# A change to a kernel

A Trainium2 kernel in Tile. Each change is traced through the code before it is run; then its result is given, and at the end why.

## The inputs

From the reference program:

~~~python
D_MODEL = 1024
BATCH = 1
SEQ = 256
DEPTH = 1
SSD_INNER = D_MODEL
SSD_HEAD_DIM = 64
SSD_HEADS = SSD_INNER // SSD_HEAD_DIM
SSD_GROUPS = 4
SSD_STATE = 128
SSD_CHUNK = 128
SSD_CONV = 4
SSD_BC = SSD_GROUPS * SSD_STATE
SSD_CONV_CH = SSD_INNER + 2 * SSD_BC
DT_MIN = 0.001
DT_MAX = 0.1
ATT_HEAD_DIM = 64
ATT_HEADS = D_MODEL // 128
ATT_INNER = ATT_HEADS * ATT_HEAD_DIM
Q_BLOCK = 128
N_GROUPS = 4
EXPERTS_PER_GROUP = 4
N_EXPERTS = N_GROUPS * EXPERTS_PER_GROUP
TOP_K = 2
EXPERT_FF = D_MODEL // 2
IN_SIZES = (SSD_INNER, SSD_CONV_CH, SSD_HEADS, ATT_INNER, ATT_INNER, ATT_INNER, ATT_HEADS, D_MODEL, D_MODEL)
N_IN = sum(IN_SIZES)
N_MOD = 6
DEEPNORM_ALPHA = (2 * DEPTH) ** 0.25
DEEPNORM_BETA = (8 * DEPTH) ** -0.25
LN_EPS = 1e-5
MLA_HEADS = 8
MLA_Q_RANK = 384
MLA_KV_RANK = 256
MLA_NOPE_DIM = 128
MLA_ROPE_DIM = 64
MLA_V_DIM = D_MODEL // MLA_HEADS
ROPE_THETA = 10000.0
DIL_GROUPS = ((128, 1), (512, 4), (2048, 16))
DIL_HEADS = 8
REL_BUCKETS = 32
def setup_inputs(seed=0):
    out = dict(first_inputs(seed))
    for name, value in second_inputs(seed + 1).items():
        if name != "x":
            out[name + "_2"] = value
    return out
def setup_inputs(seed=0):
    import zlib
    import numpy as np
    out = dict(_drawn_inputs(seed))
    spreads = {}
    factors = {'b_mod': 4.32,
     'conv_b': 6.065,
     'd_skip': 4.253,
     'ssd_norm_w': 5.117,
     'b_router_group': 6.068,
     'b_router_expert': 8.0,
     'b_ada_2': 4.324,
     'g_norm_mix_2': 8.0,
     'g_q_lat_2': 8.0,
     'g_kv_lat_2': 8.0,
     'rel_bias_2': 2.836,
     'g_norm_ffn_2': 7.043,
     'g_final_2': 2.773}
    for name, (base, spread) in spreads.items():
        noise = np.random.default_rng([zlib.crc32(name.encode()), seed]).standard_normal(out[name].shape)
        drawn = base * np.exp(spread * noise) if base else spread * noise
        out[name] = __import__('jax').numpy.asarray(drawn.astype(out[name].dtype))
    for name, factor in factors.items():
        out[name] = (out[name] * factor).astype(out[name].dtype)
    return out
~~~

## The kernel

This version passes the check below. Parts that the changes do not touch are left out, as marked.

~~~python
import math
from collections import deque
from contextlib import ExitStack
import numpy as np
import concourse.bass as bass
import concourse.tile as tile
from concourse import mybir
F32 = mybir.dt.float32
BF = mybir.dt.bfloat16
F32R = mybir.dt.float32r
I32 = mybir.dt.int32
AF = mybir.ActivationFunctionType
# ... lines 13 to 70 left out
    "norms": lambda i: columns(i["ssd_norm_w"], i["ln1_g"], i["ln1_b"], i["ln2_g"], i["ln2_b"], i["g_norm_mix_2"],
                               i["g_norm_ffn_2"], i["g_final_2"], i["g_q_lat_2"], i["g_kv_lat_2"]),
    "wr": lambda i: row_blocks(i["w_router_group"][0], i["w_router_expert"][0]),
    "wr2": lambda i: row_blocks(i["w_router_2"][0]),
    "b_ada_2": lambda i: columns(i["b_ada_2"]),
    "rel": lambda i: np.concatenate([i["rel_bias_2"], np.zeros((96, 24), np.float32)], 0),
}
ORDER = ("cond", "ident", "b_mod", "wdf", "rowb", "conv", "uincl", "uexcl", "mqk", "msl", "norms", "wr", "wr2", "b_ada_2", "rel",
         "band0", "band1", "pair16", "iota", "low", "diff", "freq", "perm")
WIDTH = {"cond": 16, "wdf": 192, "rowb": 76, "b_mod": 48, "conv": 80, "norms": 69, "wr": 160, "wr2": 128, "b_ada_2": 48,
         "rel": 24} | {k: v.shape[1] for k, v in host_consts().items()}
CONST_AT = {}
_at = 0
for _k in ORDER:
    CONST_AT[_k] = (_at, _at + WIDTH[_k])
    _at += WIDTH[_k]
def host_arrays(inputs):
    parts = host_consts()
    parts.update({k: f(inputs) for k, f in SMALL.items()})
    pos = inputs["positions_2"].reshape(256)
    kinds = [pos.reshape(256 // d, d).T.ravel() for d in (1, 4, 16)]
    keys = np.concatenate([np.concatenate([np.broadcast_to(np.roll(k, -8 * j), (32, 256)) for j in range(4)], 0)
                           for k in kinds], 1)
    queries = np.broadcast_to(np.concatenate(kinds)[None, :], (128, 768))
    return {"consts": np.ascontiguousarray(np.concatenate([parts[k] for k in ORDER], 1)),
            "pos": np.ascontiguousarray(np.concatenate([keys, queries, pos.reshape(2, 128).T], 1))}
def shaped(ap, shape):
    if len(shape) == 1:
        return ap
    names = "abcd"[:len(shape)]
    return ap.rearrange(f"p ({' '.join(names)}) -> p {' '.join(names)}", **{k: s for k, s in zip(names, shape)})
class Arena:
    def __init__(self, kernel, ap, n, plan):
        self.k, self.n, self.plan = kernel, n, plan
        self.at = {i: ap[:, i * U:(i + 1) * U] for i in range(n)}
        self.freed = {i: -1 for i in range(n)}
        self.event = 0
        self.stream, self.next, self.ready, self.lent = [], 0, deque(), []
        self.log = {"acts": [0], "cap": [n], "used": {}, "order": [], "reclaimed": -1}
        if plan is not None:
            self.stream = plan["order"]
            self.room = np.array(plan["cap"]) - np.array(plan["acts"])
    def extend(self, ap, n):
        for i in range(n):
            self.at[self.n + i] = ap[:, i * U:(i + 1) * U]
            self.freed[self.n + i] = self.event
        self.n += n
        self.tick(0)
    def lend(self, ap, n):
        for i in range(n):
            self.at["lent", i] = ap[:, i * U:(i + 1) * U]
            self.lent.append(("lent", i))
        if self.plan is not None:
            self.pump()
    def reclaim(self):
        self.log["reclaimed"] = self.event
        self.lent = []
    def tick(self, acts):
        self.event += 1
        self.log["acts"].append(self.log["acts"][-1] + acts)
        self.log["cap"].append(self.n)
        if self.plan is not None:
            self.pump()
    def pump(self):
        while self.next < len(self.stream):
            end = self.plan["used"][self.next]
            if self.lent and self.event < end <= self.plan["reclaimed"]:
                self.issue(end, self.lent.pop(0))
            elif self.event < end and self.room[self.event:end].min() >= 1:
                self.issue(end)
            else:
                return
    def issue(self, end, u=None):
        label = self.stream[self.next]
        src, a, b = self.k.source(*label)
        self.next += 1
        if u is None:
            u = self.pick()
            if self.plan is not None:
                self.room[self.event:end] -= 1
# ... lines 151 to 156 stand in the diff
        assert self.freed, "out of on-chip memory"
        u = min(self.freed, key=lambda i: (self.freed[i], i))
        del self.freed[u]
        return u
    def weights(self, *label):
        i = len(self.log["order"])
        self.log["order"].append(label)
        if self.plan is None:
            self.stream.append(label)
        if not self.ready:
            self.issue(self.event)
        got, u, t = self.ready.popleft()
        assert got == label, (got, label)
        return (u, i), t
    def used(self, w):
        u, i = w
        if isinstance(u, tuple):
            self.lent.append(u)
        else:
            self.freed[u] = self.event + 1
        self.log["used"][i] = self.event + 1
        self.tick(0)
    def take(self):
        u = self.pick()
        self.tick(1)
        return u
    def give(self, *us):
        for u in us:
            for w in u if isinstance(u, (list, tuple)) else (u,):
                self.freed[w] = self.event + 1
                self.tick(-1)
    def v(self, u, *shape, off=0):
        n = int(np.prod(shape))
        assert off + n <= U
        return shaped(self.at[u][:, off:off + n], shape)
class Kernel:
    def __init__(self, tc, I, out, dbg=None, plan=None):
        self.tc, self.nc, self.I, self.out, self.plan = tc, tc.nc, I, out, plan
        self.dbg = dbg or {}
        self.flip = 0
        self.waiting, self.side = deque(), deque()
    def banks(self, **n):
        if self.psum is not None:
            self.psum.close()
        self.psum = ExitStack()
        self.pspool = self.psum.enter_context(self.tc.tile_pool(name="psum", bufs=1, space=PSUM))
        self.nbanks = n
    def ps(self, tag="B"):
        return self.pspool.tile([128, 512], F32, tag=tag, name="ps" + tag, bufs=self.nbanks[tag])
    def tmp(self, n=512, dtype=F32, tag=None):
        return self.tmpp.tile([128, n], dtype, tag=tag or f"t{n}", name="tmp")
    def mm(self, out, lhsT, rhs, start, stop):
        self.nc.tensor.matmul(out, lhsT, rhs, start=start, stop=stop, skip_group_check=True)
    def tp(self, out, in_):
        n = in_.shape[0]
        self.nc.tensor.transpose(out, in_, self.ident[:n, :n])
    def copy(self, out, in_):
        self.flip ^= 1
        if self.flip:
            self.nc.vector.tensor_copy(out, in_)
        else:
            self.nc.scalar.activation(out, in_, AF.Copy)
    def affine(self, out, in_, scale, bias):
        self.flip ^= 1
        if self.flip:
            return self.nc.vector.tensor_scalar(out, in_, scale, bias, op0=OP.mult, op1=OP.add)
        return self.nc.scalar.activation(out, in_, AF.Identity, bias=bias, scale=scale)
    def scaled(self, out, in_, scale):
        self.flip ^= 1
        if self.flip:
            self.nc.vector.tensor_scalar(out, in_, scale, None, op0=OP.mult)
        else:
            self.nc.scalar.activation(out, in_, AF.Copy, scale=scale)
    def source(self, kind, name, *at):
        w = self.I[name]
        if kind == "block":
            col, ncols, k, n = at
            return w.rearrange("o (k p) n -> p (o k) n", p=128)[:, k:k + n, col:col + ncols], n, ncols
        if kind == "rows":
            return w.rearrange("o (k p) n -> p (o k) n", p=128)[:, at[0], None, :], 1, w.shape[2]
        if kind == "mod":
# ... lines 238 to 266 left out
    def split(self, hi, lo, src):
        self.nc.scalar.activation(hi, src, AF.Copy)
        self.nc.vector.tensor_tensor(lo, src, hi.bitcast(F32), op=OP.subtract)
    def split_block(self, name, col, body, ncols=512, kc=8):
        for k0 in range(0, kc, 4):
            u, t = self.A.weights("block", name, col, ncols, k0, 4)
            for k in range(4):
                hi, lo = (self.wr.tile([128, 512], F32R, tag=i, name=i)[:, :ncols] for i in ("wh", "wl"))
                self.split(hi, lo, t[:, k])
                body(k0 + k, (hi, lo))
# ... lines 277 to 283 left out
    def aside(self, n=None):
        while self.side and n != 0:
            if next(self.side[0], self) is self:
# ... lines 287 to 293 left out
    def steps_n3(self, x, name, col, ncols, emit, kc=8):
        p = [self.ps("A") for _ in range(2)]
        def body(k, w):
            for c in range(2):
                for n, (a, b) in enumerate(((0, 0), (1, 0), (0, 1))):
                    self.mm(p[c][:, :ncols], x[a][:, k, c * 128:c * 128 + 128], w[b], k == 0 and n == 0,
                            k == kc - 1 and n == 2)
        yield from self.split_block(name, col, body, ncols, kc)
        for c in range(2):
            emit(c, p[c][:, :ncols])
        yield
    def steps_t3(self, x, name, col, emit):
        p = [self.ps("A") for _ in range(2)]
        def body(k, w):
            for j in range(4):
                for n, (a, b) in enumerate(((0, 0), (0, 1), (1, 0))):
                    self.mm(p[j // 2][:, (j % 2) * 256:(j % 2) * 256 + 256], w[a][:, j * 128:j * 128 + 128], x[b][:, k, :],
                            j % 2 == 0 and k == 0 and n == 0, k == 7 and n == 2)
        yield from self.split_block(name, col, body)
        for j in range(4):
            emit(j, p[j // 2][:, (j % 2) * 256:(j % 2) * 256 + 256])
        yield
    def hilo(self, name, n=8):
        return tuple(self.xr.tile([128, n, 256], F32R, tag="x" + i, name=name + i) for i in "hl")
    def transpose_tok(self, src, nblk, emit):
        for k0 in range(0, nblk, 2):
            p = self.ps()
            for k in range(k0, min(k0 + 2, nblk)):
                for c in range(2):
                    self.tp(p[:, (k - k0) * 256 + c * 128:(k - k0) * 256 + c * 128 + 128],
                            src(c)[:, k * 128:k * 128 + 128])
                emit(k, p[:, (k - k0) * 256:(k - k0) * 256 + 256])
    def stats(self, src):
        nc = self.nc
        st = self.tmpp.tile([128, 2, 6], F32, tag="bnst", name="st")
        mv = self.tmpp.tile([128, 2], F32, tag="bnmv", name="mv")
        for i in range(2):
            nc.vector.bn_stats(st[:, i, :], src[:, i * 512:i * 512 + 512])
        nc.vector.bn_aggr(mv, st)
        return mv
    def rstd(self, var, eps, scale=1.0):
        nc = self.nc
        n = var.shape[-1]
        r, v, t = (self.tmpp.tile([128, n], F32, tag=f"{i}std{n}", name=i) for i in "rvt")
        nc.scalar.activation(r, var, AF.Abs_reciprocal_sqrt, bias=self.eps[eps], scale=scale)
        nc.vector.tensor_scalar(v, var, scale, eps, op0=OP.mult, op1=OP.add)
        nc.vector.scalar_tensor_tensor(t, r, -0.5, v, op0=OP.mult, op1=OP.mult)
        nc.vector.tensor_tensor(t, t, r, op=OP.mult)
        nc.vector.scalar_tensor_tensor(r, t, 1.5, r, op0=OP.add, op1=OP.mult)
        return r
    def layernorm(self, out, src):
        mv = self.stats(src)
        r = self.rstd(mv[:, 1:2], 1e-5)
        self.nc.vector.tensor_scalar(out, src, mv[:, 0:1], r, op0=OP.subtract, op1=OP.mult)
    def sumsq(self, out, src):
        nc = self.nc
        h = self.tmpp.tile([128, 2], F32, tag="sumsq", name="sumsq")
        for i in range(2):
            junk = self.tmp(512)
            nc.scalar.activation(junk, src[:, i * 512:i * 512 + 512], AF.Square, accum_out=h[:, i:i + 1])
        nc.vector.tensor_tensor(out, h[:, 0:1], h[:, 1:2], op=OP.add)
    def bcast(self, out, col):
        for k0 in range(0, 8, 4):
            p = self.ps()
            for k in range(k0, k0 + 4):
                self.mm(p[:, (k - k0) * 128:(k - k0) * 128 + 128],
                        col[:, k:k + 1].to_broadcast([128, 128]), self.ident, True, True)
            self.copy(out[:, k0 * 128:k0 * 128 + 512], p)
    def put(self, name, ap):
        if name in self.dbg:
            self.nc.sync.dma_start(self.dbg[name], ap)
    def setup(self, es, units):
        tc, nc, I = self.tc, self.nc, self.I
        self.cst = es.enter_context(tc.tile_pool(name="cst", bufs=1))
        self.tmpp = es.enter_context(tc.tile_pool(name="tmp", bufs=3))
        self.psum = None
        self.banks(A=4, B=4)
        arena = self.cst.tile([128, units * U], F32, name="arena")
        self.A = Arena(self, arena, units, self.plan)
        c = self.cst
# ... lines 374 to 381 stand in the diff
        self.conv_w = b["conv"][:, :64].rearrange("p (k c) -> p k c", k=4)
        self.conv_b = b["conv"][:, 64:]
        self.b_mod = [b["b_mod"], b["b_ada_2"]]
        self.ssdw, self.ln1g, self.ln1b, self.ln2g, self.ln2b, self.gmix, self.gffn, self.gfin = (
            b["norms"][:, 8 * i:8 * i + 8] for i in range(8))
# ... lines 387 to 392 stand in the diff
            nc.vector.tensor_copy(t, b[k])
        self.fold = b["mqk"][:, :32]
        nc.vector.tensor_tensor(self.fold, b["ident"][:, 0:32], b["ident"][:, 32:64], op=OP.add)
        for j in (64, 96):
# ... lines 397 to 411 stand in the diff
        for k in range(8):
            u, t = self.A.weights("mod", "w_ada_2" if m else "w_mod", g, k)
            st = self.sc[:, m * 8 + k:m * 8 + k + 1].to_broadcast([128, 32])
            for j in range(4):
                self.nc.tensor.matmul(p[32 * j:32 * j + 32, :], st, t[:, j, :], start=k == 0, stop=k == 7,
                                      skip_group_check=True, tile_position=(0, 32 * j))
            self.A.used(u)
        self.modulation_end(m, g, p)
    def modulation_end(self, m, g, p):
        nc = self.nc
        row = self.tmp(512)
        nc.scalar.activation(row, p, AF.Copy)
        p2 = self.ps()
        for i in range(4):
            self.tp(p2[:, i * 128:i * 128 + 128], row[:, i * 128:i * 128 + 128])
        src = p2.rearrange("p (i j r) -> p j i r", i=4, j=4)[:, :, :, 0]
        dst = self.mod[m][:, 2 * g:2 * g + 2, :].rearrange("p v (h i) -> p (v h) i", i=4)
        bias = self.b_mod[m][:, 16 * g:16 * g + 16].rearrange("p (j i) -> p j i", i=4)
        nc.vector.tensor_tensor(dst, src, bias, op=OP.add)
    def modulation_steps(self, m, g, mine):
        nc, A = self.nc, self.A
        box = []
        def step(k):
            u, t = A.weights("mod", "w_ada_2" if m else "w_mod", g, k)
            if k == 0:
                box.append(A.take())
            acc = A.v(box[0], 4, 512)
            c = self.sc[:, m * 8 + k:m * 8 + k + 1]
            for j in range(4):
                if j < mine and k == 0:
                    nc.vector.tensor_scalar(acc[:, j], t[:, j], c, None, op0=OP.mult)
                elif j < mine:
                    nc.vector.scalar_tensor_tensor(acc[:, j], t[:, j], c, acc[:, j], op0=OP.mult, op1=OP.add)
                else:
                    o = acc[:, j] if k == 0 else t[:, j]
                    nc.scalar.activation(o, t[:, j], AF.Copy, scale=c)
                    if k:
                        nc.gpsimd.tensor_tensor(acc[:, j], acc[:, j], t[:, j], op=OP.add)
            A.used(u)
        def end():
            p = self.ps()
            for j in range(4):
                nc.tensor.matmul(p[32 * j:32 * j + 32, :], self.ones[:, 0:32], A.v(box[0], 4, 512)[:, j, :], start=True,
                                 stop=True, skip_group_check=True, tile_position=(0, 32 * j))
            A.give(box[0])
            self.modulation_end(m, g, p)
        return [lambda k=k: step(k) for k in range(8)] + [end]
    def fill(self, n=None):
        for _ in range(len(self.waiting) if n is None else min(n, len(self.waiting))):
            self.waiting.popleft()()
    def mixer1(self, es):
        tc, nc, I, A = self.tc, self.nc, self.I, self.A
        sp = es.enter_context(tc.tile_pool(name="m1", bufs=1))
        self.wr = es.enter_context(tc.tile_pool(name="wr1", bufs=WR))
        self.xr = es.enter_context(tc.tile_pool(name="xr1", bufs=1))
        self.negi = sp.tile([128, 64], F32, name="negi")
        nc.vector.tensor_scalar(self.negi, self.ident[:, :64], -1.0, None, op0=OP.mult)
        w_in = "w_in"
        X = self.X
        self.modulation(0, 0)
        xnu = A.take()
        XN = A.v(xnu, 2, 1024)
        HS = self.hilo("h1", 12)
        H = tuple(h[:, :8] for h in HS)
        for c in range(2):
            self.layernorm(XN[:, c], X[:, c])
        mod = self.mod[0]
        sc1 = sp.tile([128, 8], F32, name="sc1")
        nc.vector.tensor_scalar(sc1, mod[:, 1, :], 1.0, None, op0=OP.add)
        self.transpose_tok(lambda c: XN[:, c], 8, self.affine_split(H, sc1, mod[:, 0, :]))
        A.give(xnu)
        wdf = shaped(self.c["wdf"], (8, 24))
        wdh, wdl = (shaped(h[:, 8, :192], (8, 24)) for h in HS)
        self.split(wdh, wdl, wdf)
        p = self.ps()
        for c in range(2):
            for k in range(8):
                for n, (a, b) in enumerate(((0, wdh), (0, wdl), (1, wdh))):
                    self.mm(p[:, c * 24:c * 24 + 24], H[a][:, k, c * 128:c * 128 + 128], b[:, k, :],
                            k == 0 and n == 0, k == 7 and n == 2)
# ... lines 492 to 520 left out
        self.mm(p[:, 40:48], self.ones, AFt[:, 0, 16:24], False, False)
        self.mm(p[:, 48:64], self.ones, AFt[:, 0, 0:16], False, True)
# ... lines 523 to 658 left out
        for c in range(2):
# ... lines 660 to 663 left out
            for g0 in (0, 2):
                py = self.ps("L")
                for g in (g0, g0 + 1):
# ... lines 667 to 684 left out
                    next(att, None)
# ... lines 686 to 739 left out
        self.bcast(GT1, mod[:, 2, :])
# ... lines 741 to 792 left out
    def cols(self, at, n):
        return lambda k: self.blob[:, at + n * k:at + n * k + 32]
# ... lines 795 to 810 left out
    def route1(self, normed):
        nc, c, mod = self.nc, self.c, self.mod[0]
# ... lines 813 to 818 left out
        nc.vector.tensor_scalar(sc, mod[:, 4, :], 1.0, None, op0=OP.add)
        self.sums(self.rs[0], mod[:, 3, :], w, n)
        nc.vector.tensor_tensor(self.rs[0], self.rs[0], self.rowb[:, 56:76], op=OP.add)
        nc.vector.tensor_tensor(w3, w3, sc[:, :, None].to_broadcast([128, 8, n]), op=OP.mult)
        self.sums(self.rs[1], self.ones, w, n)
        if normed:
            nc.vector.tensor_copy(w2, w3)
        else:
            self.sums(self.rs[2], self.ln1b, w, n)
            nc.vector.tensor_tensor(w2, w3, self.ln1g[:, :, None].to_broadcast([128, 8, n]), op=OP.mult)
            self.sums(self.rs[3], self.ones, v2, n)
# ... lines 830 to 833 left out
    def route2(self):
        nc, c, mod = self.nc, self.c, self.mod[1]
# ... lines 836 to 838 left out
        nc.vector.scalar_tensor_tensor(self.gs, mod[:, 4, :], 1.0, self.gffn, op0=OP.add, op1=OP.mult)
        self.sums(self.rs, mod[:, 3, :], w, n)
# ... lines 841 to 861 left out
    def bias_load(self):
        self.pfu = self.A.take()
        self.nc.scalar.dma_start(self.A.v(self.pfu, 1538).bitcast(I32), self.I["pos"])
    def bias_setup(self, e2, steps):
        tc, nc, I, A = self.tc, self.nc, self.I, self.A
        sp = e2.enter_context(tc.tile_pool(name="bs", bufs=1))
        self.steps = [steps[:, 512 * i:512 * i + 512].bitcast(BF).rearrange("p (k q) -> p k q", k=8) for i in range(2)]
# ... lines 869 to 875 left out
        part = sp.tile([128, 24], BF, name="dpart")
        self.dtab = sp.tile([128, 3, 3, 4, 8], BF, name="dtab")
# ... lines 878 to 977 left out
    def slots(self, sp, mask, n_extra=0):
        nc = self.nc
        mb = sp.tile([128, 2, 16], BF, name="slotmask")
# ... lines 981 to 984 left out
        self.mm(p[:, 16:32], self.onesb, mb[:, 0], False, False)
        for c in range(2):
            self.mm(p[:, 32:48], self.onesb, mb[:, c], False, c == 1)
# ... lines 988 to 994 left out
    def moe1(self, es):
        tc, nc, I, A, X = self.tc, self.nc, self.I, self.A, self.X
# ... lines 997 to 999 left out
        mod = self.mod[0]
# ... lines 1001 to 1020 left out
        nc.vector.tensor_scalar(sc2, mod[:, 4, :], 1.0, None, op0=OP.add)
        aff = lambda o, p, k: self.affine(o, p, sc2[:, k:k + 1], mod[:, 3, k:k + 1])
# ... lines 1023 to 1134 left out
        for pr in range(9):
# ... lines 1136 to 1147 left out
            if pr == 0:
                with tc.issue_after(done.ins):
                    self.bcast(GT2, mod[:, 5, :])
# ... lines 1151 to 1175 left out
    def moe1_late(self, sp, parts, aff, late, most_i, GT2):
        tc, nc, I, A, X = self.tc, self.nc, self.I, self.A, self.X
# ... lines 1178 to 1181 left out
        with tc.If(n > 64):
# ... lines 1183 to 1187 left out
            with tc.For_i(0, 16, 1) as e:
                nc.sync.dma_start(gcol, dram[bass.ds(e, 1)].rearrange("o p c -> p (o c)"))
                h = []
                for w in (I["w_gate"], I["w_up"]):
# ... lines 1192 to 1205 left out
                wd = I["w_down"][0, bass.ds(e, 1)].rearrange("o (k p) n -> p (o k) n", p=128)
# ... lines 1207 to 1240 left out
    def mixer2(self, es):
        tc, nc, I, A, X = self.tc, self.nc, self.I, self.A, self.X
# ... lines 1243 to 1245 left out
        self.wr = e32.enter_context(tc.tile_pool(name="wr3", bufs=WR))
        self.xr = e32.enter_context(tc.tile_pool(name="xr3", bufs=1))
        mod = self.mod[1]
# ... lines 1249 to 1255 left out
        xnu, _, _ = self.rms_t(lambda gs: self.affine_split(H, gs, mod[:, 0, :]), sq, self.gmix, mod[:, 1, :])
# ... lines 1257 to 1280 left out
        for lo, hi, g, j0 in ((0, 384, self.gq, 0), (384, 640, self.gkv, 3)):
            n = hi - lo
            ss = sp.tile([128, 2], F32, name=f"ss{j0}")
            for c in range(2):
                junk = self.tmp(512)
                nc.scalar.activation(junk[:, :n], CQ[:, c, lo:hi], AF.Square, accum_out=ss[:, c:c + 1])
            r = self.rstd(ss, 1e-6, 1.0 / n)
            for c in range(2):
                nc.vector.tensor_scalar(CQ[:, c, lo:hi], CQ[:, c, lo:hi], r[:, c:c + 1], None, op0=OP.mult)
            self.transpose_tok(lambda c: CQ[:, c, lo:hi], n // 128,
# ... lines 1291 to 1414 left out
        nc.scalar.dma_start(A.v(pu, 2048), I["consts"][:, CONST_AT["perm"][0]:])
# ... lines 1416 to 1494 left out
        self.bcast(GT1, mod[:, 2, :])
# ... lines 1496 to 1507 left out
    def moe2(self, es):
        tc, nc, I, A, X = self.tc, self.nc, self.I, self.A, self.X
        sp = es.enter_context(tc.tile_pool(name="m4", bufs=1))
        rg = es.enter_context(tc.tile_pool(name="ring4", bufs=2))
        mod = self.mod[1]
# ... lines 1513 to 1556 left out
        for e in range(16):
            if e % 4 == 0:
# ... lines 1559 to 1563 left out
                    nc.vector.tensor_tensor(aff, aff, b16(rinv), op=OP.mult)
                for k0 in (0, 4):
                    p = self.ps()
                    for k in range(k0, k0 + 4):
                        o = p[:, (k - k0) * 128:(k - k0) * 128 + 128]
                        for c in range(2):
                            self.mm(o, X[:, c, k * 128:k * 128 + 128], S[:, c].rearrange("p e s -> p (e s)"), c == 0, c == 1)
                        done = self.affine(XE[:, k], o, self.gs[:, k:k + 1], mod[:, 3, k:k + 1])
            es_ = slice(e % 4 * 32, e % 4 * 32 + 32)
            h = []
            for w in ("w_gate_2", "w_up_2"):
                p = self.ps()
                for k in range(8):
                    u, wt = A.weights("row", w, e, k)
                    for j in range(4):
                        self.mm(p[32 * j:32 * j + 32], XE[:, k, es_], wt[:, j, :], k == 0, k == 7)
                    A.used(u)
                h.append(p)
            if e == 0:
                with tc.issue_after(done.ins):
                    bu = A.take()
                    GT2, GF = A.v(bu, 512), A.v(bu, 1024, off=1024)
                    self.bcast(GF, mod[:, 5, :])
                    for hf in range(2):
                        r = slice(64 * hf, 64 * hf + 64)
                        nc.vector.tensor_copy(GT2[r], GF[r, hf * 512:hf * 512 + 512])
                    self.bcast(GF, self.gfin)
            sg = self.tmp(512)
            nc.scalar.activation(sg, h[0], AF.Silu)
            nc.vector.tensor_tensor(sg, sg, h[1], op=OP.mult)
            p = self.ps()
            for f in range(4):
                self.tp(p[:, f * 128:f * 128 + 128], sg[:, f * 128:f * 128 + 128])
            hT = self.tmp(512)
            self.copy(hT, p)
            p = self.ps()
            sg4 = self.tmp(256)
            for c in range(2):
                nc.gpsimd.tensor_scalar(sg4[:, c * 128:c * 128 + 128].rearrange("p (r s) -> p r s", r=4),
                                        S[:, c, e % 4, None, :].to_broadcast([128, 4, 32]), aff[:, c, e:e + 1], None, op0=OP.mult)
                self.tp(p[:, c * 128:c * 128 + 128], sg4[:, c * 128:c * 128 + 128])
            og = self.tmp(256)
            self.copy(og, p[:, :256])
            pd = self.ps()
            for i in range(8):
                u, wt = A.weights("halves", "w_down_2", e, i)
                for hf in range(2):
                    for r in range(2):
                        kk = 8 * r + i
                        q = 2 * hf + r
                        self.mm(pd[32 * q:32 * q + 32], hT[:, (kk % 4) * 128 + (kk // 4) * 32:(kk % 4) * 128 + (kk // 4) * 32 + 32],
                                wt[:, r, hf * 512:hf * 512 + 512], i == 0, i == 7)
                A.used(u)
            ye = self.tmp(512)
            nc.vector.tensor_tensor(ye, pd, GT2, op=OP.mult)
            for c in range(2):
                for hf in range(2):
                    r = slice(64 * hf, 64 * hf + 64)
                    self.mm(acc[c][hf], og[r, c * 128:c * 128 + 128], ye[r], e == 0, e == 15)
        for c in range(2):
            for hf in range(2):
                cs = slice(hf * 512, hf * 512 + 512)
                nc.vector.tensor_tensor(X[:, c, cs], X[:, c, cs], acc[c][hf], op=OP.add)
            s = self.tmpp.tile([128, 1], F32, tag="ssq", name="s")
            self.sumsq(s, X[:, c])
            r = self.rstd(s, 1e-6, 1.0 / 1024)
            nc.vector.scalar_tensor_tensor(X[:, c], X[:, c], r, GF, op0=OP.mult, op1=OP.mult)
            nc.sync.dma_start(self.out[0, c * 128:c * 128 + 128, :], X[:, c])
        A.give(bu, hu)
    def load_x(self):
        self.xu = self.A.pick()
        self.X = self.A.v(self.xu, 2, 1024)
        for c in range(2):
            self.nc.sync.dma_start(self.X[:, c], self.I["x"][0, c * 128:c * 128 + 128, :])
        self.A.tick(1)
class Planned(Exception):
    pass
def trace(tc, I, out, phases, dbg, plan):
    K = Kernel(tc, I, out, dbg, plan)
    with ExitStack() as es:
# ... lines 1644 to 1649 stand in the diff
        else:
            for m, g in {2: ((0, 1), (0, 2), (1, 0)), 3: ((1, 0),), 4: ((1, 1), (1, 2))}[phases[0]]:
                K.modulation(m, g)
            if phases[0] == 2:
                prs, part = K.route1(True)
                for i in range(4):
                    part(i // 2, i % 2 * 4)
                K.nc.vector.tensor_copy(K.q, K.route_end(prs, 20))
        if 2 in phases or 3 in phases:
            with ExitStack() as e2:
                if 2 in phases:
                    K.moe1(e2)
                else:
                    K.bias_load()
                    for f in K.bias_setup(e2, K.A.v(K.A.take(), 1024)):
                        f()
        if 3 in phases:
            K.mixer2(es)
        if 4 in phases:
            K.moe2(es)
        K.psum.close()
        if plan is None:
            raise Planned(K.A.log)
def build(tc, I, out, phases=(1, 2, 3, 4), dbg=None):
    import concourse.bacc as bacc
    nc = bacc.Bacc("TRN2", target_bir_lowering=False, num_devices=1)
    dram = lambda n, ap, kind: nc.dram_tensor(n, ap.shape, ap.dtype, kind=kind).ap()
    I0 = {n: dram("plan_" + n, ap, "ExternalInput") for n, ap in I.items()}
    try:
        with tile.TileContext(nc) as t0:
            trace(t0, I0, dram("plan_out", out, "ExternalOutput"), phases, None, None)
    except Planned as e:
        plan = e.args[0]
    trace(tc, I, out, phases, dbg, plan)
UNITS, EXT, WR, LENT = 18, 5, 4, 2
_INS = ['x', 'w_mod', 'w_in', 'w_ssd_o', 'w_att_o', 'w_o', 'w_gate', 'w_up', 'w_down', 'w_ada_2', 'w_in_2', 'w_uq_2', 'w_ukv_2',
        'w_out_2', 'w_gate_2', 'w_up_2', 'w_down_2']
def kernel(**inputs):
    import concourse.bacc as bacc
    from concourse.bass_utils import run_bass_kernel_spmd
    nc = bacc.Bacc("TRN2", target_bir_lowering=False, num_devices=1)
    given = {n: np.ascontiguousarray(inputs[n]) for n in _INS}
    given.update(host_arrays(inputs))
    arrays, I = {}, {}
    for n, a in given.items():
        arrays[f"in_{n}_dram"] = a
        I[n] = nc.dram_tensor(f"in_{n}_dram", a.shape, mybir.dt.from_np(a.dtype), kind="ExternalInput").ap()
    out = nc.dram_tensor("out_0_dram", (1, 256, 1024), F32, kind="ExternalOutput").ap()
    with tile.TileContext(nc) as tc:
        build(tc, I, out)
    r = run_bass_kernel_spmd(nc, [arrays], core_ids=[0])
    return r.results[0]["out_0_dram"]
~~~

## The check

Each version is built for the chip and then run in the instruction-level simulator with its race detector on. The run must end, and the outputs must be finite and agree with the reference within bounds. A version can fail by a data race, a semaphore race, a deadlock, NaN or inf, wrong values, a read of memory that it has not written, or a refusal by the build. The simulator fills memory that was never written with NaN and refuses most reads of bytes that still belong to an earlier tile. Tile gives a tile its slot at its first write; tiles of one tag take their slots in the order in which the code first writes them, while other ready work may be reordered; a deadlock over slots is found when the kernel is built.

## Change 1, to the kernel above

~~~diff
--- before.py
+++ after.py
@@ -151,6 +151,9 @@
         t = shaped(self.at[u][:, :a * b], (a, b))
         self.k.nc.sync.dma_start(t, src)
         self.ready.append((label, u, t))
+        if self.next in self.k.later:
+            lo, hi = self.k.later.pop(self.next)
+            self.k.nc.sync.dma_start(self.k.blob[:, lo:hi], self.k.I["consts"][:, lo:hi])
     def pick(self):
         if self.plan is None:
             self.freed[self.event % self.n] = 0
@@ -374,8 +377,8 @@
         n_blob = CONST_AT["perm"][0]
         blob = c.tile([128, n_blob], F32, name="blob")
         cut = (0, CONST_AT["b_mod"][0], CONST_AT["norms"][0], n_blob)
-        for lo, hi in zip(cut, cut[1:]):
-            nc.scalar.dma_start(blob[:, lo:hi], I["consts"][:, lo:hi])
+        nc.scalar.dma_start(blob[:, :cut[1]], I["consts"][:, :cut[1]])
+        self.later = {6: cut[1:3], 8: cut[2:4]}
         self.blob, self.route = blob, None
         b = self.c = {k: blob[:, lo:hi] for k, (lo, hi) in CONST_AT.items() if hi <= n_blob}
         self.ident, self.uincl, self.rowb = b["ident"], b["uincl"], b["rowb"]
@@ -387,6 +390,17 @@
         self.gq, self.gkv = b["norms"][:, 64:67], b["norms"][:, 67:69]
         self.sc = c.tile([128, 16], F32, name="sc")
         nc.scalar.activation(self.sc, b["cond"], AF.Silu)
+        self.ones = c.tile([128, 128], F32, name="ones")
+        nc.vector.memset(self.ones, 1.0)
+        self.onesb = c.tile([128, 128], BF, name="onesb")
+        nc.vector.memset(self.onesb, 1.0)
+        self.eps = {}
+        for e in (1e-5, 1e-6):
+            self.eps[e] = c.tile([128, 1], F32, name=f"eps{len(self.eps)}")
+            nc.vector.memset(self.eps[e], e)
+        self.mod = [c.tile([128, 6, 8], F32, name=f"mod{i}") for i in range(2)]
+    def constants(self):
+        nc, c, b = self.nc, self.cst, self.c
         self.identb, self.uexb, self.mqkb, self.mslb = (c.tile([128, 128], BF, name=k + "b")
                                                         for k in ("ident", "uexcl", "mqk", "msl"))
         for t, k in ((self.identb, "ident"), (self.uexb, "uexcl"), (self.mqkb, "mqk"), (self.mslb, "msl")):
@@ -397,15 +411,6 @@
             nc.vector.tensor_tensor(self.fold, self.fold, b["ident"][:, j:j + 32], op=OP.add)
         self.four = c.tile([128, 4], F32, name="four")
         nc.vector.tensor_scalar(self.four, self.c["iota"][:, 0:4], -1.0, 4.0, op0=OP.mult, op1=OP.add)
-        self.ones = c.tile([128, 128], F32, name="ones")
-        nc.vector.memset(self.ones, 1.0)
-        self.onesb = c.tile([128, 128], BF, name="onesb")
-        nc.vector.memset(self.onesb, 1.0)
-        self.eps = {}
-        for e in (1e-5, 1e-6):
-            self.eps[e] = c.tile([128, 1], F32, name=f"eps{len(self.eps)}")
-            nc.vector.memset(self.eps[e], e)
-        self.mod = [c.tile([128, 6, 8], F32, name=f"mod{i}") for i in range(2)]
     def modulation(self, m, g):
         nc = self.nc
         p = self.ps("A")
@@ -1644,6 +1649,7 @@
         K.setup(es, UNITS)
         K.load_x()
         K.A.pump() if plan is not None else None
+        K.constants()
         if 1 in phases:
             with ExitStack() as e1:
                 K.mixer1(e1)
~~~

### Trace

1. The diff, hunk by hunk.
- `issue`: after a weight DMA, if `self.next` is a key of `self.k.later`, a DMA on the sync queue writes `blob[:, lo:hi]` from `consts`.
- `setup`, loads: three scalar-queue DMAs become one, for `[0, cut[1])`. `self.later = {6: cut[1:3], 8: cut[2:4]}`.
- `setup`, tail: `ones`, `onesb`, `eps` and `mod` move up. `identb` and its three siblings, `fold` and `four` move to `constants()`.
- `trace`: `K.constants()` runs after `K.A.pump()`, before `mixer1`.

2. Do the three ranges cover the blob? `cut = (0, b_mod, norms, n_blob)`. ORDER begins `cond` (16), `ident` (128), so `cut[1]` is 144. `cut[1:3]` is (144, norms start) and `cut[2:4]` is (norms start, n_blob). Each has two members, so `lo, hi` unpacks. The ranges are adjacent and disjoint, and they end where the old last one ended.

3. Do names exist when `issue` reads them? `issue` runs only from `pump` or `weights`. The `Arena` constructor does not pump. The first planned `pump` comes from `self.A.tick(1)` at the end of `load_x`, after `setup` has set `self.later`, `self.blob` and `self.c`. `self.k.I` is set in `__init__`, and `"consts"` is used the same way in `setup`.

4. In the real pass, does `next` reach 6 and 8 before the readers are traced? Cap is 18 and acts after `load_x` is 1, so room is 17 from event 1. The first labels are the eight `"mod"` ones of `modulation(0, 0)`, with no `take` among them. Planning gives `used[0] = 2`, `used[1] = 3`, up to `used[7] = 9`. At event 1, entry 0 tests `room[1:2]`, 17, and issues, leaving 16. Entry 5 tests `room[1:7]`, whose minimum is 12 at event 1; it issues, `next` becomes 6, and part two is written. Entry 7 sees a minimum of 10 over `room[1:9]`, issues, and `next` becomes 8; part three is written. All of this falls inside the `tick(1)` pump. `lent` is empty, so the other branch plays no part. `next` rises by one per issue, so neither key can be skipped, and `pop` lets each fire once.

5. Who reads parts two and three first? In `setup` only `b["cond"]` is read, by the Silu, and it is in part one; the `conv_w`, `b_mod`, `ssdw` and `gq` lines only form views. `constants()` reads `ident` (part one), `uexcl`, `mqk`, `msl` (part two) and `iota` (part three), all traced after step 4's DMAs. `modulation_end` reads `b_mod` later, as does `mixer1` for `wdf`. Tile records these reads after the DMA writes and makes the semaphore waits, so queue order is not relied on.

6. `fold` overwrites `b["mqk"][:, :32]`. Could the late DMA land over it, or could `mqkb` be copied afterwards? The part two DMA precedes the fold write in trace order, so it is a tracked write-after-write. `mqkb` is copied in the loop above the fold. Both orders hold.

7. The planning pass behaves differently: `load_x` does not issue, and the `pump()` line is skipped when `plan is None`. So `constants()` is traced there before parts two and three are written, and `fold` is written before the DMA that covers it. Does this reach the checked program? That pass uses its own `nc` and `Kernel`, and ends in `raise Planned(K.A.log)`; only the log is taken. `blob` already has a first write there from the scalar DMA. Every label and tick stays as it was, so the plan is unchanged. The fresh `Kernel` in the second pass gets its own `later` dictionary.

8. Can the sync queue block? The two blob DMAs follow six and eight weight loads into arena units picked for the first time, plus the X loads. None waits on a consumer, and the blob ranges have no earlier reader. No wait cycle forms.

9. Legality and space. Both sides are F32 with 128 partitions, and the DMA goes SBUF from DRAM on SP, a plain HWDGE copy. The Trainium skill's DMA page says a reader must wait for the full completion count; Tile supplies that wait. The `cst` tiles are the same set with the same names, allocated before the `m1` pool opens, so the SBUF total does not move. The moved memsets read nothing. `constants` defines `nc`, `c`, `b`, and `self.c["iota"]` resolves.

10. Weighing: no fault found. The riskiest new access is the read of `b["uexcl"]` and `self.c["iota"]` in `constants()`, closed by the pump in `load_x`, which issues at least eight entries with room 17. The forecast is a pass; what remains is unseen behaviour of the discarded planning trace.

Verdict before the run: it passes the check (chance of passing: 94 in 100).

### Result

The version passed the check.

## Why change 1 passed

A near version read memory that it had not written, or went out of bounds:

~~~text
RuntimeError: Attempt to read data for sbuf tensor blob_65 (id: 7) accessed memory that's uninitialized
~~~

From that version to this one:

~~~diff
--- before.py
+++ after.py
@@ -391,4 +391,15 @@
         self.sc = c.tile([128, 16], F32, name="sc")
         nc.scalar.activation(self.sc, b["cond"], AF.Silu)
+        self.ones = c.tile([128, 128], F32, name="ones")
+        nc.vector.memset(self.ones, 1.0)
+        self.onesb = c.tile([128, 128], BF, name="onesb")
+        nc.vector.memset(self.onesb, 1.0)
+        self.eps = {}
+        for e in (1e-5, 1e-6):
+            self.eps[e] = c.tile([128, 1], F32, name=f"eps{len(self.eps)}")
+            nc.vector.memset(self.eps[e], e)
+        self.mod = [c.tile([128, 6, 8], F32, name=f"mod{i}") for i in range(2)]
+    def constants(self):
+        nc, c, b = self.nc, self.cst, self.c
         self.identb, self.uexb, self.mqkb, self.mslb = (c.tile([128, 128], BF, name=k + "b")
                                                         for k in ("ident", "uexcl", "mqk", "msl"))
@@ -401,13 +412,4 @@
         self.four = c.tile([128, 4], F32, name="four")
         nc.vector.tensor_scalar(self.four, self.c["iota"][:, 0:4], -1.0, 4.0, op0=OP.mult, op1=OP.add)
-        self.ones = c.tile([128, 128], F32, name="ones")
-        nc.vector.memset(self.ones, 1.0)
-        self.onesb = c.tile([128, 128], BF, name="onesb")
-        nc.vector.memset(self.onesb, 1.0)
-        self.eps = {}
-        for e in (1e-5, 1e-6):
-            self.eps[e] = c.tile([128, 1], F32, name=f"eps{len(self.eps)}")
-            nc.vector.memset(self.eps[e], e)
-        self.mod = [c.tile([128, 6, 8], F32, name=f"mod{i}") for i in range(2)]
     def modulation(self, m, g):
         nc = self.nc
@@ -1648,4 +1650,5 @@
         K.load_x()
         K.A.pump() if plan is not None else None
+        K.constants()
         if 1 in phases:
             with ExitStack() as e1:
~~~

The easiest break was a read of the blob before its later parts were loaded. `setup` now loads only `blob[:, :cut[1]]`, which holds `cond` and `ident`. The rest is written inside `issue`, when `self.next` reaches 6 and 8. In the real pass the first pump is the one in `self.A.tick(1)` of `load_x`. Seventeen units are free there, and the first eight weight loads fit, so both blob DMAs are traced in that call. `K.constants()` stands after `K.load_x()`, so its reads of `uexcl`, `mqk`, `msl` and `iota` follow the writes in code order, and Tile adds the waits.

The near version had the same casts, the `fold` sums and `four` in `setup`, before `load_x`. No write of those columns had been traced yet, so no dependency held the reads back. Its message names `blob_65` as uninitialized. The pair is not named; likely it is the cast of `b["uexcl"]`, the first of these reads outside part one. The rule comes from the check's text and the message: never-written memory may not be read by instructions such as these casts and sums. That Tile orders a read only behind writes already traced comes from its description.

On a chip. No chip run of this version is shown, and a pass in the simulator leaves that open.

The trace in hindsight. The forecast was right. Step 4 decided it, with step 5 listing the readers. Recounted: room at event 1 is 18 - 1 = 17, entry 5 sees 17 - 5 = 12, entry 7 sees 17 - 7 = 10, and `used[7]` is 9. Step 2's 144 rests on the width of `ident`, whose definition is left out; the [128, 128] cast from `b["ident"]` supports it. Step 10 credits the pump in `load_x` alone; the place of `K.constants()` after it is the other half, as the near version shows. The result settles the doubt left about the discarded planning pass in step 7: tracing `constants()` there before the late loads did not stop the build.

To carry over. When a load is moved from setup into a later issue routine, find the first call that actually traces it in the real pass, and check that every read of each loaded column range is traced after that call.
